# A change to a kernel

A Trainium2 kernel in Tile. Each change is traced through the code before it is run; then its result is given, and at the end why.

## The inputs

From the reference program:

~~~python
D_MODEL = 1024
BATCH = 1
SEQ = 256
DEPTH = 2
MLA_HEADS = 4
MLA_NOPE = 128
MLA_ROPE = 64
MLA_V = 128
MLA_Q_RANK = 384
MLA_KV_RANK = 256
ROPE_THETA = 10000.0
DIFF_HEADS = 4
DIFF_QK = 64
DIFF_V = 2 * DIFF_QK
MIX_WIDTH = MLA_HEADS * MLA_V + DIFF_HEADS * DIFF_V
IN_SIZES = (MLA_Q_RANK, MLA_KV_RANK, MLA_ROPE,
            DIFF_HEADS * 2 * DIFF_QK, DIFF_HEADS * 2 * DIFF_QK, DIFF_HEADS * DIFF_V)
IN_COLS = MLA_Q_RANK + MLA_KV_RANK + MLA_ROPE + 3 * DIFF_HEADS * 2 * DIFF_QK
NUM_BUCKETS = 32
MAX_DISTANCE = 128
D_FF_DENSE = 2816
N_EXPERTS = 8
TOP_K = 2
D_FF_EXPERT = 3584
N_DENSE = (DEPTH + 1) // 2
N_MOE = DEPTH // 2
DN_ALPHA = (2 * DEPTH) ** 0.25
DN_BETA = (8 * DEPTH) ** -0.25
BLOCK_Q = 128
kernel_name = "hybrid_mla_diffattn_deepnorm_moe"
_drawn_inputs = setup_inputs
def setup_inputs(seed: int = 0) -> dict:
    key = jax.random.key(seed)
    ks = jax.random.split(key, 24)
    def nrm(k, shape, scale):
        return jax.random.normal(k, shape, jnp.float32) * scale
    col_scale = jnp.concatenate([jnp.ones((IN_COLS - DIFF_HEADS * DIFF_V,), jnp.float32),
                                 jnp.full((DIFF_HEADS * DIFF_V,), DN_BETA, jnp.float32)])
    return {
        "x": nrm(ks[0], (BATCH, SEQ, D_MODEL), 1.0),
        "rel_bias": nrm(ks[1], (NUM_BUCKETS, DIFF_HEADS), 0.5),
        "w_in": nrm(ks[2], (DEPTH, D_MODEL, IN_COLS), D_MODEL ** -0.5) * col_scale,
        "mla_q_norm": 1.0 + nrm(ks[3], (DEPTH, MLA_Q_RANK), 0.02),
        "mla_kv_norm": 1.0 + nrm(ks[4], (DEPTH, MLA_KV_RANK), 0.02),
        "mla_w_uq": nrm(ks[5], (DEPTH, MLA_Q_RANK, MLA_HEADS * (MLA_NOPE + MLA_ROPE)), MLA_Q_RANK ** -0.5),
        "mla_w_uk": nrm(ks[6], (DEPTH, MLA_KV_RANK, MLA_HEADS * MLA_NOPE), MLA_KV_RANK ** -0.5),
        "mla_w_uv": nrm(ks[7], (DEPTH, MLA_KV_RANK, MLA_HEADS * MLA_V), MLA_KV_RANK ** -0.5 * DN_BETA),
        "diff_lambda": nrm(ks[8], (DEPTH, 4, DIFF_QK), 0.1),
        "diff_norm": 1.0 + nrm(ks[9], (DEPTH, DIFF_V), 0.02),
        "w_o": nrm(ks[10], (DEPTH, MIX_WIDTH, D_MODEL), MIX_WIDTH ** -0.5 * DN_BETA),
        "ln1_g": 1.0 + nrm(ks[11], (DEPTH, D_MODEL), 0.02),
        "ln1_b": nrm(ks[12], (DEPTH, D_MODEL), 0.02),
        "ln2_g": 1.0 + nrm(ks[13], (DEPTH, D_MODEL), 0.02),
        "ln2_b": nrm(ks[14], (DEPTH, D_MODEL), 0.02),
        "ffn_w_gate": nrm(ks[15], (N_DENSE, D_MODEL, D_FF_DENSE), D_MODEL ** -0.5 * DN_BETA),
        "ffn_w_up": nrm(ks[16], (N_DENSE, D_MODEL, D_FF_DENSE), D_MODEL ** -0.5 * DN_BETA),
        "ffn_w_down": nrm(ks[17], (N_DENSE, D_FF_DENSE, D_MODEL), D_FF_DENSE ** -0.5 * DN_BETA),
        "moe_router": nrm(ks[18], (N_MOE, D_MODEL, N_EXPERTS), D_MODEL ** -0.5),
        "moe_w_gate": nrm(ks[19], (N_MOE, N_EXPERTS, D_MODEL, D_FF_EXPERT), D_MODEL ** -0.5 * DN_BETA),
        "moe_w_up": nrm(ks[20], (N_MOE, N_EXPERTS, D_MODEL, D_FF_EXPERT), D_MODEL ** -0.5 * DN_BETA),
        "moe_w_down": nrm(ks[21], (N_MOE, N_EXPERTS, D_FF_EXPERT, D_MODEL), D_FF_EXPERT ** -0.5 * DN_BETA),
    }
def setup_inputs(seed=0):
    import zlib
    import numpy as np
    out = dict(_drawn_inputs(seed))
    spreads = {}
    factors = {'mla_q_norm': 8.0, 'mla_kv_norm': 8.0, 'diff_lambda': 4.604, 'diff_norm': 8.0}
    for name, (base, spread) in spreads.items():
        noise = np.random.default_rng([zlib.crc32(name.encode()), seed]).standard_normal(out[name].shape)
        drawn = base * np.exp(spread * noise) if base else spread * noise
        out[name] = __import__('jax').numpy.asarray(drawn.astype(out[name].dtype))
    for name, factor in factors.items():
        out[name] = (out[name] * factor).astype(out[name].dtype)
    return out
~~~

## The kernel

This version passes the check below. Parts that the changes do not touch are left out, as marked.

~~~python
import math
from contextlib import ExitStack
import numpy as np
import concourse.bass as bass
import concourse.bacc as bacc
import concourse.tile as tile
from concourse import mybir
from concourse.bass_utils import run_bass_kernel_spmd
from concourse.masks import make_identity
F32 = mybir.dt.float32
F32R = mybir.dt.float32r
BF16 = mybir.dt.bfloat16
I32 = mybir.dt.int32
AF = mybir.ActivationFunctionType
ALU = mybir.AluOpType
AX = mybir.AxisListType
PSUM = bass.MemoryType.PSUM
DRAM = bass.MemoryType.DRAM
P = 128
S = 256
D = 1024
KD = D // P
DEPTH = 2
HEADS = 4
NOPE, ROPE = 128, 64
QR, KVR = 384, 256
FF = 2816
E = 8
FE = 3584
RAW, RAW2 = 4, 3
NBUCKET = 32
MAXDIST = 128
ALPHA = (2 * DEPTH) ** 0.25
NEG = -1.0e30
C_KV, C_KR, C_DQ, C_DK, C_DV = 384, 640, 704, 1216, 1728
_INS = ['x', 'rel_bias', 'w_in', 'mla_q_norm', 'mla_kv_norm', 'mla_w_uq', 'mla_w_uk', 'mla_w_uv',
# ... lines 37 to 42 left out
    rope = np.stack([np.cos(ang), np.sin(ang)], axis=1).astype(f)
# ... lines 44 to 55 left out
def bcast(ap, n=P):
    return bass.AP(tensor=ap.tensor, offset=ap.offset, ap=[[0, n]] + [list(d) for d in ap.ap])
def body(ctx, nc, tc, a, out, n_experts=E):
    sync, act, dve, pool, pe = nc.sync, nc.scalar, nc.vector, nc.gpsimd, nc.tensor
    const = ctx.enter_context(tc.tile_pool(name="const", bufs=1))
    raw = ctx.enter_context(tc.tile_pool(name="raw", bufs=RAW))
    dram = ctx.enter_context(tc.tile_pool(name="dram", bufs=1, space=DRAM))
    ident = const.tile([P, P], F32, name="ident")
    make_identity(nc, ident)
    neghalf = const.tile([P, 8], F32, name="neghalf")
    pool.memset(neghalf, -0.5)
    x_sb = const.tile([P, 2, D], F32, name="x_sb")
    def load(ap, src):
        sync.dma_start(ap, src)
        return ap
    def piece(src, parts=1):
        k, n = src.shape[1], src.shape[2]
        t = raw.tile([P, 4096], F32, name="piece")
        v = t[:, :k * n].rearrange("p (a b) -> p a b", b=n)
        for i in range(parts):
            ks = slice(i * k // parts, (i + 1) * k // parts)
            load(v[:, ks], src[:, ks])
        return v
    def rows(ap):
        return ap.rearrange("(k p) f -> p k f", p=P)
    with tc.tile_pool(name="pre", bufs=1) as pre, \
            tc.tile_pool(name="split", bufs=4) as sp, \
            tc.tile_pool(name="work", bufs=1) as wk, \
            tc.tile_pool(name="ps_acc", bufs=4, space=PSUM) as ps_acc, \
            tc.tile_pool(name="ps_mm", bufs=2, space=PSUM) as ps_mm, \
            tc.tile_pool(name="ps_tr", bufs=2, space=PSUM) as ps_tr:
        for t in range(2):
            load(x_sb[:, t], a['x'][0, t * P:(t + 1) * P])
        rope = pre.tile([P, 2, 2, 32], F32, name="rope")
        buck = wk.tile([NBUCKET + 1, 2 * S], F32, name="cT0")
        relb = pre.tile([NBUCKET + 1, HEADS], F32, name="relb")
        lamp = wk.tile([P, DEPTH, 4, 64], F32, name="ropet")
        gq = pre.tile([P, DEPTH, 3], F32, name="gq")
        gkv = pre.tile([P, DEPTH, 2], F32, name="gkv")
        gd = pre.tile([P, DEPTH], F32, name="gd")
        bias = pre.tile([P, HEADS, S], F32, name="bias")
        mask = pre.tile([P, S], F32, name="mask")
        neglam = pre.tile([P, DEPTH], F32, name="neglam")
        pool.memset(relb, 1.0)
        pool.dma_start(relb[:NBUCKET], a['rel_bias'])
        pool.dma_start(buck, a['c_bucket'])
        pool.dma_start(lamp, bcast(a['diff_lambda']))
        pool.dma_start(rope, a['c_rope'].rearrange("(t p) c d -> p t c d", p=P))
        with nc.allow_non_contiguous_dma(reason="a few hundred norm weights"):
            pool.dma_start(gq, a['mla_q_norm'].rearrange("l (k p) -> p l k", p=P))
            pool.dma_start(gkv, a['mla_kv_norm'].rearrange("l (k p) -> p l k", p=P))
            pool.dma_start(gd, a['diff_norm'].rearrange("l p -> p l"))
# ... lines 108 to 110 left out
        def bias_tables():
            tabp = ps_tr.tile([P, 512], F32, name="tr")
            pe.matmul(tabp[:HEADS], relb, buck, start=True, stop=True)
            tab = wk.tile([HEADS, 2 * S], F32, name="cT1")
            dve.tensor_copy(tab, tabp[:HEADS])
            tabd = dram.tile([HEADS, 2 * S], F32, name="tabd")
            pool.dma_start(tabd, tab)
            shifted = wk.tile([P, HEADS, S], F32, name="aT0")
            pool.dma_start(shifted, bass.AP(tensor=tabd.tensor, offset=tabd.offset,
                                            ap=[[1, P], [2 * S, HEADS], [1, S]]))
            flip = wk.tile([P, P], F32, name="do")
            pool.memset(flip, 0.0)
            pool.affine_select(out=flip, in_=flip, compare_op=ALU.not_equal, fill=1.0, base=1 - P,
                               pattern=[[1, P]], channel_multiplier=1)
            for hp in range(2):
                fl = ps_tr.tile([P, 512], F32, name="tr")
                pe.matmul(fl, flip, shifted[:, 2 * hp:2 * hp + 2].rearrange("p h n -> p (h n)"),
                          start=True, stop=True)
                dve.tensor_copy(bias[:, 2 * hp:2 * hp + 2], fl.rearrange("p (h n) -> p h n", h=2))
            lam = wk.tile([P, DEPTH, 2], F32, name="ss")
            lprod = wk.tile([P, DEPTH * 2, 64], F32, name="krr")
            lv = lamp.rearrange("p l (c two) d -> p (l c) two d", two=2)
            dve.tensor_mul(lprod, lv[:, :, 0], lv[:, :, 1])
            dve.tensor_reduce(lam.rearrange("p l c -> p (l c)"), lprod, axis=AX.X, op=ALU.add)
            act.activation(lam, lam, AF.Exp)
            dve.tensor_sub(neglam, lam[:, :, 1], lam[:, :, 0])
            for l in range(DEPTH):
                li = 0.8 - 0.6 * math.exp(-0.3 * l)
                dve.tensor_scalar(neglam[:, l:l + 1], neglam[:, l:l + 1], -li, None, op0=ALU.add)
                dve.tensor_scalar(gd[:, l:l + 1], gd[:, l:l + 1], 1.0 - li, None, op0=ALU.mult)
        def split_into(h, lo, src):
            act.activation(h, src, AF.Copy)
            dve.tensor_sub(lo, src, h.bitcast(F32))
        def split(src):
            k, n = src.shape[1], src.shape[2]
            h = sp.tile([P, 1024], F32R, name="wh")
            lo = sp.tile([P, 1024], F32R, name="wl")
            hv = h[:, :k * n].rearrange("p (a b) -> p a b", b=n)
            lv = lo[:, :k * n].rearrange("p (a b) -> p a b", b=n)
            split_into(hv, lv, src)
            return hv, lv
        def mm3(ps, lt, rt, start, stop):
            pe.matmul(ps, lt[1], rt[0], start=start, stop=False)
            pe.matmul(ps, lt[0], rt[0], start=False, stop=False)
            pe.matmul(ps, lt[0], rt[1], start=False, stop=stop)
        def at(pair, *idx):
            return tuple(p[idx] for p in pair)
        ALL = slice(None)
        TS = [slice(t * P, (t + 1) * P) for t in range(2)]
        xT = [wk.tile([P, KD, S], F32R, name=n) for n in ("xTh", "xTl")]
        def to_xT(t):
            for q in range(2):
                tp = ps_tr.tile([P, 512], F32, name="tr")
                for j in range(4):
                    k = 4 * q + j
                    pe.transpose(tp[:, j * P:(j + 1) * P], x_sb[:, t, k * P:(k + 1) * P], ident)
                split_into(*at(xT, ALL, slice(4 * q, 4 * q + 4), TS[t]), tp.rearrange("p (k n) -> p k n", k=4))
        def power(dst, src, n):
            pool.tensor_tensor(dst, src, neghalf[:, :n], ALU.pow)
        def gain_bias(g, b, l):
            gt = wk.tile([P, D], F32, name="cT0")
            bt = wk.tile([P, D], F32, name="cT1")
            pool.dma_start(gt, bcast(a[g][l]))
            pool.dma_start(bt, bcast(a[b][l]))
            return gt, bt
        def layer_norm(t, gb, src):
            st = wk.tile([P, 2, 6], F32, name="st", bufs=2)
# ... lines 178 to 181 left out
            mv = wk.tile([P, 2], F32, name="mv", bufs=2)
            rs = wk.tile([P, 1], F32, name="rs", bufs=2)
# ... lines 184 to 191 left out
        def proj_T(pc, n, evac):
            for m in range(n):
                w = split(pc[:, :, m * P:(m + 1) * P])
                ps = ps_mm.tile([P, 512], F32, name="mm")
                for k in range(KD):
                    mm3(ps[:, :S], at(w, ALL, k), at(xT, ALL, k), k == 0, k == KD - 1)
                evac(m, ps[:, :S])
        def proj(pc, lT, kt, evac):
            ks, n = pc.shape[1], pc.shape[2]
            pss = [ps_acc.tile([P, 512], F32, name="acc") for _ in range(2)]
            for k0 in range(0, ks, 2):
                kn = min(2, ks - k0)
                w = split(pc[:, k0:k0 + kn])
                for k in range(k0, k0 + kn):
                    for t in range(2):
                        mm3(pss[t][:, :n], at(lT, ALL, kt + k, TS[t]), at(w, ALL, k - k0), k == 0, k == ks - 1)
            for t in range(2):
                evac(t, pss[t][:, :n])
        def copy_to(dst):
            return lambda i, ps: act.activation(dst[:, i], ps, AF.Copy)
        def out_proj(pss, lT, w, wk0, k, t, first, last):
            for hf in range(2):
                mm3(pss[t][hf], at(lT, ALL, k, TS[t]), at(w, ALL, wk0, slice(hf * 512, (hf + 1) * 512)), first, last)
        def mixer(l, begin):
# ... lines 216 to 222 left out
            pukv = raw.tile([P, 4096], F32, name="piece")
# ... lines 224 to 227 left out
            dv = pre.tile([P, 2, 512], F32, name="dv")
            wdv = [split(pdv[:, k:k + 2]) for k in range(0, KD, 2)]
            for t in range(2):
                begin(t)
                ps = ps_mm.tile([P, 512], F32, name="mm")
# ... lines 233 to 235 left out
            dqT = pre.tile([P, HEADS, S], F32, name="qT")
            dkT = pre.tile([P, HEADS, S], F32, name="kT")
            proj_T(pdq, HEADS, copy_to(dqT))
            if l == 0:
                bias_tables()
            proj_T(pdk, HEADS, copy_to(dkT))
            aT = [wk.tile([P, HEADS, S], F32, name=f"aT{kt}") for kt in range(2)]
            def transposed(src, dst, i):
                for kt in range(i + 1):
                    tp = ps_tr.tile([P, 512], F32, name="tr")
                    for h in range(HEADS):
                        pe.transpose(tp[:, h * P:(h + 1) * P], src[:, h, kt * P:(kt + 1) * P], ident)
                    act.activation(dst[kt][:, :, TS[i]], tp.rearrange("p (h n) -> p h n", h=HEADS), AF.Copy)
            def softmax(L, n, kn):
                nm = wk.tile([P, 8], F32, name="nm", bufs=2)
                sm = wk.tile([P, 8], F32, name="sm", bufs=2)
                dve.tensor_reduce(nm[:, :n], L[:, :n, :kn], axis=AX.X, op=ALU.max, negate=True)
                for j in range(n):
                    act.activation(L[:, j, :kn], L[:, j, :kn], AF.Exp, bias=nm[:, j:j + 1], accum_out=sm[:, j:j + 1])
                dve.reciprocal(sm[:, :n], sm[:, :n])
                return sm
            diff_L = []
            for i in range(2):
                kn = (i + 1) * P
                off = (1 - i) * P
                L = wk.tile([P, 8, kn], F32, name=f"L{i}")
                for hp in range(2):
                    pss = [ps_mm.tile([P, 512], F32, name="mm") for _ in range(2)]
                    for hh in range(2):
                        for c in range(2):
                            h, cs = 2 * hp + hh, slice(c * 64, (c + 1) * 64)
                            pe.matmul(pss[c][:, hh * S:hh * S + kn], dqT[cs, h, TS[i]], dkT[cs, h, :kn],
                                      start=True, stop=True)
                    for c in range(2):
                        dve.scalar_tensor_tensor(
                            L[:, 4 * c + 2 * hp:4 * c + 2 * hp + 2, :kn],
                            pss[c].rearrange("p (h n) -> p h n", h=2)[:, :, :kn], 0.125,
                            bias[:, 2 * hp:2 * hp + 2, off:off + kn], op0=ALU.mult, op1=ALU.add)
                sm = softmax(L, 8, kn)
                dve.tensor_scalar(sm[:, 4:8], sm[:, 4:8], neglam[:, l:l + 1], None, op0=ALU.mult)
                for h in range(HEADS):
                    dve.tensor_scalar(L[:, 4 + h, :kn], L[:, 4 + h, :kn], sm[:, 4 + h:5 + h], None, op0=ALU.mult)
                    dve.scalar_tensor_tensor(L[:, h, :kn], L[:, h, :kn], sm[:, h:h + 1], L[:, 4 + h, :kn],
                                             op0=ALU.mult, op1=ALU.add)
                diff_L.append(L)
            cT = [wk.tile([P, 5, S], F32, name=f"cT{j}").bitcast(F32R) for j in range(2)]
            cq = wk.tile([P, 2, QR], F32, name="cq")
            ck = wk.tile([P, 2, KVR + ROPE], F32, name="ck")
            ss = wk.tile([P, 4], F32, name="ss")
            krT = pre.tile([P, S], F32, name="krT")
            junk = wk.tile([P, 512], BF16, name="junk")
            def rotate(dst, src, t, n):
                c = rope[:, t, 0].unsqueeze(1).to_broadcast([P, n, 32])
                s = rope[:, t, 1].unsqueeze(1).to_broadcast([P, n, 32])
                tmp = wk.tile([P, 4, 2, 32], F32, name="ropet")
                sv = src.rearrange("p n (two d) -> p n two d", two=2)
                dv_ = dst.rearrange("p n (two d) -> p n two d", two=2)
                for hf in range(2):
                    dve.tensor_mul(dv_[:, :, hf], sv[:, :, hf], c)
                    dve.tensor_mul(tmp[:, :n, hf], sv[:, :, 1 - hf], s)
                dve.tensor_sub(dv_[:, :, 0], dv_[:, :, 0], tmp[:, :n, 0])
                dve.tensor_add(dv_[:, :, 1], dv_[:, :, 1], tmp[:, :n, 1])
            def ev_cq(t, ps):
                dve.tensor_copy(cq[:, t], ps)
                act.activation(junk[:, :QR], cq[:, t], AF.Square, accum_out=ss[:, t:t + 1])
            def ev_ck(t, ps):
                dve.tensor_copy(ck[:, t], ps)
                act.activation(junk[:, :KVR], ck[:, t, :KVR], AF.Square, accum_out=ss[:, 2 + t:3 + t])
            proj(pcq, xT, 0, ev_cq)
            proj(pkv, xT, 0, ev_ck)
            dve.tensor_scalar(ss[:, :2], ss[:, :2], 1.0 / QR, 1e-6, op0=ALU.mult, op1=ALU.add)
            dve.tensor_scalar(ss[:, 2:], ss[:, 2:], 1.0 / KVR, 1e-6, op0=ALU.mult, op1=ALU.add)
            power(ss, ss, 4)
            krr = wk.tile([P, 2, 2, 64], F32, name="krr")
            for t in range(2):
                dve.tensor_scalar(cq[:, t], cq[:, t], ss[:, t:t + 1], None, op0=ALU.mult)
                dve.tensor_scalar(ck[:, t, :KVR], ck[:, t, :KVR], ss[:, 2 + t:3 + t], None, op0=ALU.mult)
                for j0, n, src, g in ((0, 3, cq, gq), (3, 2, ck, gkv)):
                    tp = ps_tr.tile([P, 512], F32, name="tr")
                    for j in range(n):
                        pe.transpose(tp[:, j * P:(j + 1) * P], src[:, t, j * P:(j + 1) * P], ident)
                    for j in range(n):
                        gj = g[:, l, j:j + 1]
                        act.activation(cT[0][:, j0 + j, TS[t]], tp[:, j * P:(j + 1) * P], AF.Copy, scale=gj)
                        dve.scalar_tensor_tensor(cT[1][:, j0 + j, TS[t]], tp[:, j * P:(j + 1) * P], gj,
                                                 cT[0][:, j0 + j, TS[t]].bitcast(F32), op0=ALU.mult, op1=ALU.subtract)
                rotate(krr[:, t, 0:1], ck[:, t, KVR:].unsqueeze(1), t, 1)
                dve.tensor_copy(krr[:, t, 1], krr[:, t, 0])
                tp = ps_tr.tile([P, 512], F32, name="tr")
                pe.transpose(tp[:, :P], krr[:, t].rearrange("p a b -> p (a b)"), ident)
                dve.tensor_copy(krT[:, TS[t]], tp[:, :P])
            mT = [wk.tile([P, KD, S], F32R, name=n) for n in ("mTh", "mTl")]
            for i in range(2):
                transposed(diff_L[i], aT, i)
                ps = ps_acc.tile([P, 512], F32, name="acc")
                for h in range(HEADS):
                    hs = slice(h * P, (h + 1) * P)
                    for kt in range(i + 1):
                        pe.matmul(ps[:, hs], aT[kt][:, h, TS[i]], dv[:, kt, hs], start=kt == 0, stop=kt == i)
                o = wk.tile([P, HEADS, P], F32, name="do")
                dve.tensor_copy(o.rearrange("p h d -> p (h d)"), ps)
                sq = wk.tile([P, 4], F32, name="sq", bufs=2)
                for h in range(HEADS):
                    act.activation(junk[:, :P], o[:, h], AF.Square, accum_out=sq[:, h:h + 1])
                dve.tensor_scalar(sq, sq, 1.0 / P, 1e-5, op0=ALU.mult, op1=ALU.add)
                power(sq, sq, 4)
                for h in range(HEADS):
                    dve.tensor_scalar(o[:, h], o[:, h], sq[:, h:h + 1], None, op0=ALU.mult)
                tp = ps_tr.tile([P, 512], F32, name="tr")
                for h in range(HEADS):
                    pe.transpose(tp[:, h * P:(h + 1) * P], o[:, h], ident)
                tv = tp.rearrange("p (h n) -> p h n", h=HEADS)
                act.activation(mT[0][:, 4:, TS[i]], tv, AF.Copy, scale=gd[:, l:l + 1])
                dve.scalar_tensor_tensor(mT[1][:, 4:, TS[i]], tv, gd[:, l:l + 1], mT[0][:, 4:, TS[i]].bitcast(F32),
                                         op0=ALU.mult, op1=ALU.subtract)
            qnT = pre.tile([P, HEADS, S], F32, name="qT")
            qrT = pre.tile([P, 2, S], F32, name="qrT")
            knT = pre.tile([P, HEADS, S], F32, name="kT")
            v = pre.tile([P, 2, 512], F32, name="v")
            for h in range(HEADS):
                w = split(puq[:, :, h * 192:h * 192 + P])
                ps = ps_mm.tile([P, 512], F32, name="mm")
# ... lines 358 to 360 left out
            wr = [sp.tile([P, 1024], F32R, name=n)[:, :768].rearrange("p (k h d) -> p k h d", k=3, h=HEADS)
# ... lines 362 to 365 left out
            for t in range(2):
                ps = ps_acc.tile([P, 512], F32, name="acc")
# ... lines 368 to 370 left out
                qr = wk.tile([P, HEADS, 64], F32, name="qr")
                rotate(qr, ps[:, :S].rearrange("p (h d) -> p h d", h=HEADS), t, HEADS)
                tp = ps_tr.tile([P, 512], F32, name="tr")
# ... lines 374 to 378 left out
            for h in range(HEADS):
                hs = slice(h * P, (h + 1) * P)
                ps = ps_mm.tile([P, 512], F32, name="mm")
# ... lines 382 to 385 left out
            mla_L = []
            for i in range(2):
                kn = (i + 1) * P
                off = (1 - i) * P
                L = diff_L[i][:, 4:]
                pss = [ps_mm.tile([P, 512], F32, name="mm") for _ in range(2)]
# ... lines 392 to 405 left out
                sm = softmax(L, 4, kn)
                for h in range(HEADS):
                    dve.tensor_scalar(L[:, h, :kn], L[:, h, :kn], sm[:, h:h + 1], None, op0=ALU.mult)
                mla_L.append(L)
            gb = gain_bias('ln1_g', 'ln1_b', l)
            pss = [[ps_acc.tile([P, 512], F32, name="acc") for _ in range(2)] for _ in range(2)]
# ... lines 412 to 415 left out
            for i in range(2):
                transposed(mla_L[i], aT, i)
                ps = ps_mm.tile([P, 512], F32, name="mm")
# ... lines 419 to 427 left out
            def finish(t):
                layer_norm(t, gb, pss[t])
                to_xT(t)
            return finish
        def dense_ffn(l, begin):
# ... lines 433 to 437 left out
            for c0, cn in chunks:
# ... lines 439 to 441 left out
                hT = [wk.tile([P, 4, S], F32, name=f"aT{j}").bitcast(F32R) for j in range(2)]
                if c0 == 0:
                    w = [[split(p_[:, k:k + 4]) for k in (0, 4)] for p_ in pc]
                    for t in range(2):
                        begin(t)
                        ps = ps_mm.tile([P, 512], F32, name="mm")
                        for m in range(2):
                            for k in range(KD):
                                mm3(ps[:, m * S:(m + 1) * S], at(xT, ALL, k, TS[t]), at(w[m][k // 4], ALL, k % 4),
                                    k == 0, k == KD - 1)
                        sg = wk.tile([P, S], F32, name="sg", bufs=2)
                        act.activation(sg, ps[:, :S], AF.Silu)
                        dve.tensor_mul(sg, sg, ps[:, S:])
                        tp = ps_tr.tile([P, 512], F32, name="tr")
# ... lines 456 to 458 left out
                    pss = [[ps_acc.tile([P, 512], F32, name="acc") for _ in range(2)] for _ in range(2)]
                else:
                    for j in range(cn):
                        ps = ps_mm.tile([P, 512], F32, name="mm")
# ... lines 463 to 466 left out
                        sg = wk.tile([P, S], F32, name="sg", bufs=2)
# ... lines 468 to 480 left out
            def finish(t):
                layer_norm(t, gb, pss[t])
                to_xT(t)
# ... lines 484 to 490 left out
def moe(ctx, nc, tc, a, out, raw, x_sb, ident, neghalf, n_experts):
    sync, act, dve, pool, pe = nc.sync, nc.scalar, nc.vector, nc.gpsimd, nc.tensor
    mc = ctx.enter_context(tc.tile_pool(name="mconst", bufs=1))
    sp = ctx.enter_context(tc.tile_pool(name="msplit", bufs=4))
    wk = ctx.enter_context(tc.tile_pool(name="mwork", bufs=2))
    raw2 = ctx.enter_context(tc.tile_pool(name="raw2", bufs=RAW2))
    ps_g = ctx.enter_context(tc.tile_pool(name="ps_g", bufs=1, space=PSUM))
    ps_y = ctx.enter_context(tc.tile_pool(name="ps_y", bufs=1, space=PSUM))
    ps_t = ctx.enter_context(tc.tile_pool(name="ps_t", bufs=2, space=PSUM))
    rt = mc.tile([P, KD, E], F32, name="rt")
    pool.dma_start(rt, a['moe_router'][0].rearrange("(k p) e -> p k e", p=P))
    iota = mc.tile([P, S], F32, name="iota")
    pool.iota(iota, pattern=[[1, S]], base=0, channel_multiplier=0, allow_small_or_imprecise_dtypes=True)
    iota4 = mc.tile([P, 4, 32], F32, name="iota4")
    pool.iota(iota4, pattern=[[0, 4], [1, 32]], base=P, channel_multiplier=0, allow_small_or_imprecise_dtypes=True)
    tri = mc.tile([P, 2, P], BF16, name="tri")
# ... lines 507 to 509 left out
    low = mc.tile([P, E, E], F32, name="low")
# ... lines 511 to 513 left out
    def split_into(h, lo, src):
        act.activation(h, src, AF.Copy)
        dve.tensor_sub(lo, src, h.bitcast(F32))
    xT = raw2.tile([P, 4096], F32, name="piece")[:, :KD * S].rearrange("p (k n) -> p k n", k=KD)
    for t in range(2):
        for q in range(2):
            tp = ps_t.tile([P, 512], F32, name="tp")
# ... lines 521 to 529 left out
    lg = mc.tile([P, 2, E], F32, name="lg")
    for t in range(2):
        ps = ps_t.tile([P, 512], F32, name="tp")
# ... lines 533 to 535 left out
    cmp = mc.tile([P, 2, E, E], F32, name="cmp")
    eq = mc.tile([P, 2, E, E], F32, name="eq")
    rank = mc.tile([P, 2, E], F32, name="rank")
    maskf = mc.tile([P, 2, E], F32, name="maskf")
    maskb = mc.tile([P, 2, E], BF16, name="maskb")
    gate = mc.tile([P, 2, E], F32, name="gate")
    nv = mc.tile([P, 4], F32, name="nv")
# ... lines 543 to 552 left out
    ps = ps_t.tile([P, 512], F32, name="tp")
# ... lines 554 to 558 left out
    pos = mc.tile([P, 2, E], F32, name="pos")
    dve.tensor_copy(pos.rearrange("p t e -> p (t e)"), ps[:, :2 * E])
    cnti = mc.tile([P, E], I32, name="cnti")
# ... lines 562 to 571 left out
    acc = mc.tile([P, 2, D], F32, name="acc")
    for t in range(2):
        dve.tensor_scalar(acc[:, t], x_sb[:, t], ALPHA, None, op0=ALU.mult)
    NC = FE // 512
    xg2 = mc.tile([P, KD, P], F32, name="xg2")
    h2 = mc.tile([P, 512], F32, name="h2")
    hT2 = mc.tile([P, 512], F32, name="hT2")
    y2 = [ps_y.tile([P, 512], F32, name=f"y2{m}") for m in range(2)]
    def gather(e, off, store):
        oh = wk.tile([P, 2, P], F32, name="oh", bufs=1)
# ... lines 582 to 584 left out
        for q in range(2):
            tp = ps_t.tile([P, 512], F32, name="tp")
# ... lines 587 to 592 left out
    def start(e):
        xg = [wk.tile([P, KD, P], F32R, name=n) for n in ("xgh", "xgl")]
        gather(e, 0, lambda ks, tp: split_into(xg[0][:, ks], xg[1][:, ks], tp))
        return xg, weights_back(e, iota[:, :P])
    def weights_back(e, slots, name="sc", bufs=2):
        so = wk.tile([P, 2, P], F32, name="so", bufs=1)
        tp = ps_t.tile([P, 512], F32, name="tp")
        for t in range(2):
            dve.tensor_scalar(so[:, t], slots, pos[:, t, e:e + 1], gate[:, t, e:e + 1],
                              op0=ALU.is_equal, op1=ALU.mult)
            pe.transpose(tp[:, t * P:(t + 1) * P], so[:, t], ident)
        sc = wk.tile([P, S], F32, name=name, bufs=bufs)
        act.activation(sc, tp[:, :S], AF.Copy)
        return sc
    turn = [0]
    def load(src):
        t = (raw if turn[0] % (RAW + RAW2) < RAW else raw2).tile([P, 4096], F32, name="piece")
        turn[0] += 1
        v = t.rearrange("p (a b) -> p a b", b=src.shape[2])
        sync.dma_start(v, src)
        return v
    def split(src, n):
        h = sp.tile([P, 1024], F32R, name="wh")
        lo = sp.tile([P, 1024], F32R, name="wl")
        hv = h.rearrange("p (a b) -> p a b", b=n)
        lv = lo.rearrange("p (a b) -> p a b", b=n)
        split_into(hv, lv, src)
        return hv, lv
    def mm3(ps, lt, rt, start, stop):
        pe.matmul(ps, lt[1], rt[0], start=start, stop=False)
        pe.matmul(ps, lt[0], rt[0], start=False, stop=False)
        pe.matmul(ps, lt[0], rt[1], start=False, stop=stop)
    def up(w, xg, between):
        ps = [ps_g.tile([P, 512], F32, name=f"gu{m}") for m in range(2)]
        sg = wk.tile([P, 512], F32, name="sg", bufs=1)
        h = wk.tile([P, 512], F32, name="h")
# ... lines 629 to 638 left out
    def turned(h):
        tp = ps_t.tile([P, 512], F32, name="tp")
        for j in range(4):
            pe.transpose(tp[:, j * P:(j + 1) * P], h[:, j * P:(j + 1) * P], ident)
        hT = [wk.tile([P, 512], F32R, name=n, bufs=1) for n in ("hTh", "hTl")]
        split_into(hT[0], hT[1], tp)
        return hT
    def down(c, w, hT, y):
        for j in range(4):
            s = split(w[:, j:j + 1], D)
            js = slice(j * P, (j + 1) * P)
            for hf in range(2):
                hs = slice(hf * 512, (hf + 1) * 512)
                mm3(y[hf], (hT[0][:, js], hT[1][:, js]), (s[0][:, 0, hs], s[1][:, 0, hs]),
                    c == 0 and j == 0, c == NC - 1 and j == 3)
    def scatter(sc, y):
        ysb = wk.tile([P, 2, 512], F32, name="ysb", bufs=1)
        act.activation(ysb[:, 0], y[0], AF.Copy)
        dve.tensor_copy(ysb[:, 1], y[1])
        for t in range(2):
            for hf in range(2):
                ps = ps_t.tile([P, 512], F32, name="tp")
                pe.matmul(ps, sc[:, t * P:(t + 1) * P], ysb[:, hf], start=True, stop=True)
                o = acc[:, t, hf * 512:(hf + 1) * 512]
                dve.tensor_add(o, o, ps)
    def up2(w, few):
        ps = [ps_t.tile([P, 512], F32, name="tp") for m in range(2)]
# ... lines 666 to 676 left out
    def down2(c, w, few):
        n = 1 if few else 4
        tp = ps_t.tile([P, 512], F32, name="tp")
# ... lines 680 to 682 left out
        for hf in range(2):
# ... lines 684 to 709 left out
    for e in range(n_experts):
# ... lines 711 to 714 left out
        y = [ps_y.tile([P, 512], F32, name=f"y{m}") for m in range(2)]
# ... lines 716 to 730 left out
    g = sp.tile([P, D], F32, name="wh")
    b = sp.tile([P, D], F32, name="wl")
    pool.dma_start(g, bcast(a['ln2_g'][1]))
    pool.dma_start(b, bcast(a['ln2_b'][1]))
    for t in range(2):
        st = wk.tile([P, 2, 6], F32, name="st")
        mv = wk.tile([P, 2], F32, name="mv")
        rs = wk.tile([P, 1], F32, name="rs")
        for hf in range(2):
# ... lines 740 to 746 left out
def kernel(**inputs):
    nc = bacc.Bacc("TRN2", target_bir_lowering=False, num_devices=1)
    arrays, aps = {}, {}
    given = {name: np.ascontiguousarray(inputs[name]) for name in _INS}
    for name, v in {**given, **constants()}.items():
        arrays[f"in_{name}_dram"] = v
        aps[name] = nc.dram_tensor(f"in_{name}_dram", v.shape, mybir.dt.from_np(v.dtype), kind="ExternalInput").ap()
    out = nc.dram_tensor("out_0_dram", (1, S, D), F32, kind="ExternalOutput").ap()
    with tile.TileContext(nc) as tc, ExitStack() as ctx:
        body(ctx, nc, tc, aps, out)
    r = run_bass_kernel_spmd(nc, [arrays], core_ids=[0])
    return r.results[0]["out_0_dram"]
~~~

## The check

Each version is built for the chip and then run in the instruction-level simulator with its race detector on. The run must end, and the outputs must be finite and agree with the reference within bounds. A version can fail by a data race, a semaphore race, a deadlock, NaN or inf, wrong values, a read of memory that it has not written, or a refusal by the build. The simulator fills memory that was never written with NaN and refuses most reads of bytes that still belong to an earlier tile. Tile gives a tile its slot at its first write; tiles of one tag take their slots in the order in which the code first writes them, while other ready work may be reordered; a deadlock over slots is found when the kernel is built.

## Change 1, to the kernel above

~~~diff
--- before.py
+++ after.py
@@ -86,10 +86,11 @@
             tc.tile_pool(name="ps_tr", bufs=2, space=PSUM) as ps_tr:
         for t in range(2):
             load(x_sb[:, t], a['x'][0, t * P:(t + 1) * P])
+        early = act
         rope = pre.tile([P, 2, 2, 32], F32, name="rope")
         buck = wk.tile([NBUCKET + 1, 2 * S], F32, name="cT0")
         relb = pre.tile([NBUCKET + 1, HEADS], F32, name="relb")
-        lamp = wk.tile([P, DEPTH, 4, 64], F32, name="ropet")
+        lamp = wk.tile([P, DEPTH, 4, 64], F32, name="aT1")
         gq = pre.tile([P, DEPTH, 3], F32, name="gq")
         gkv = pre.tile([P, DEPTH, 2], F32, name="gkv")
         gd = pre.tile([P, DEPTH], F32, name="gd")
@@ -97,14 +98,14 @@
         mask = pre.tile([P, S], F32, name="mask")
         neglam = pre.tile([P, DEPTH], F32, name="neglam")
         pool.memset(relb, 1.0)
-        pool.dma_start(relb[:NBUCKET], a['rel_bias'])
-        pool.dma_start(buck, a['c_bucket'])
-        pool.dma_start(lamp, bcast(a['diff_lambda']))
-        pool.dma_start(rope, a['c_rope'].rearrange("(t p) c d -> p t c d", p=P))
+        early.dma_start(relb[:NBUCKET], a['rel_bias'])
+        early.dma_start(buck, a['c_bucket'])
+        early.dma_start(lamp, bcast(a['diff_lambda']))
+        early.dma_start(rope, a['c_rope'].rearrange("(t p) c d -> p t c d", p=P))
         with nc.allow_non_contiguous_dma(reason="a few hundred norm weights"):
-            pool.dma_start(gq, a['mla_q_norm'].rearrange("l (k p) -> p l k", p=P))
-            pool.dma_start(gkv, a['mla_kv_norm'].rearrange("l (k p) -> p l k", p=P))
-            pool.dma_start(gd, a['diff_norm'].rearrange("l p -> p l"))
+            early.dma_start(gq, a['mla_q_norm'].rearrange("l (k p) -> p l k", p=P))
+            early.dma_start(gkv, a['mla_kv_norm'].rearrange("l (k p) -> p l k", p=P))
+            early.dma_start(gd, a['diff_norm'].rearrange("l p -> p l"))
         pool.memset(mask, 0.0)
         pool.affine_select(out=mask[:, P:], in_=mask[:, P:], compare_op=ALU.is_ge, fill=NEG, base=0,
                            pattern=[[-1, P]], channel_multiplier=1)
@@ -128,7 +129,7 @@
                           start=True, stop=True)
                 dve.tensor_copy(bias[:, 2 * hp:2 * hp + 2], fl.rearrange("p (h n) -> p h n", h=2))
             lam = wk.tile([P, DEPTH, 2], F32, name="ss")
-            lprod = wk.tile([P, DEPTH * 2, 64], F32, name="krr")
+            lprod = wk.tile([P, DEPTH * 2, 64], F32, name="ropet")
             lv = lamp.rearrange("p l (c two) d -> p (l c) two d", two=2)
             dve.tensor_mul(lprod, lv[:, :, 0], lv[:, :, 1])
             dve.tensor_reduce(lam.rearrange("p l c -> p (l c)"), lprod, axis=AX.X, op=ALU.add)
@@ -149,6 +150,17 @@
             lv = lo[:, :k * n].rearrange("p (a b) -> p a b", b=n)
             split_into(hv, lv, src)
             return hv, lv
+        UNITS = ["qT", "kT", "v", "L0", "L1a", "L1b", "cq", "rk"]
+        def unit(name):
+            return wk.tile([P, 1024], F32, name=name)
+        def split_units(srcs):
+            out_ = []
+            for i, src in enumerate(srcs):
+                pair = [unit(UNITS[2 * i + j])[:, :].rearrange("p (a b) -> p a b", b=src.shape[2]).bitcast(F32R)
+                        for j in range(2)]
+                split_into(*pair, src)
+                out_.append(tuple(pair))
+            return out_
         def mm3(ps, lt, rt, start, stop):
             pe.matmul(ps, lt[1], rt[0], start=start, stop=False)
             pe.matmul(ps, lt[0], rt[0], start=False, stop=False)
@@ -226,64 +238,22 @@
             w_o = rows(a['w_o'][l])
             pwo = {1: piece(w_o[:, 4:8]), 0: piece(w_o[:, 0:4])}
             dv = pre.tile([P, 2, 512], F32, name="dv")
-            wdv = [split(pdv[:, k:k + 2]) for k in range(0, KD, 2)]
+            wdv = split_units([pdv[:, k:k + 2] for k in range(0, KD, 2)])
             for t in range(2):
                 begin(t)
                 ps = ps_mm.tile([P, 512], F32, name="mm")
                 for k in range(KD):
                     mm3(ps, at(xT, ALL, k, TS[t]), at(wdv[k // 2], ALL, k % 2), k == 0, k == KD - 1)
                 act.activation(dv[:, t], ps, AF.Copy)
-            dqT = pre.tile([P, HEADS, S], F32, name="qT")
-            dkT = pre.tile([P, HEADS, S], F32, name="kT")
-            proj_T(pdq, HEADS, copy_to(dqT))
             if l == 0:
                 bias_tables()
-            proj_T(pdk, HEADS, copy_to(dkT))
-            aT = [wk.tile([P, HEADS, S], F32, name=f"aT{kt}") for kt in range(2)]
-            def transposed(src, dst, i):
-                for kt in range(i + 1):
-                    tp = ps_tr.tile([P, 512], F32, name="tr")
-                    for h in range(HEADS):
-                        pe.transpose(tp[:, h * P:(h + 1) * P], src[:, h, kt * P:(kt + 1) * P], ident)
-                    act.activation(dst[kt][:, :, TS[i]], tp.rearrange("p (h n) -> p h n", h=HEADS), AF.Copy)
-            def softmax(L, n, kn):
-                nm = wk.tile([P, 8], F32, name="nm", bufs=2)
-                sm = wk.tile([P, 8], F32, name="sm", bufs=2)
-                dve.tensor_reduce(nm[:, :n], L[:, :n, :kn], axis=AX.X, op=ALU.max, negate=True)
-                for j in range(n):
-                    act.activation(L[:, j, :kn], L[:, j, :kn], AF.Exp, bias=nm[:, j:j + 1], accum_out=sm[:, j:j + 1])
-                dve.reciprocal(sm[:, :n], sm[:, :n])
-                return sm
-            diff_L = []
-            for i in range(2):
-                kn = (i + 1) * P
-                off = (1 - i) * P
-                L = wk.tile([P, 8, kn], F32, name=f"L{i}")
-                for hp in range(2):
-                    pss = [ps_mm.tile([P, 512], F32, name="mm") for _ in range(2)]
-                    for hh in range(2):
-                        for c in range(2):
-                            h, cs = 2 * hp + hh, slice(c * 64, (c + 1) * 64)
-                            pe.matmul(pss[c][:, hh * S:hh * S + kn], dqT[cs, h, TS[i]], dkT[cs, h, :kn],
-                                      start=True, stop=True)
-                    for c in range(2):
-                        dve.scalar_tensor_tensor(
-                            L[:, 4 * c + 2 * hp:4 * c + 2 * hp + 2, :kn],
-                            pss[c].rearrange("p (h n) -> p h n", h=2)[:, :, :kn], 0.125,
-                            bias[:, 2 * hp:2 * hp + 2, off:off + kn], op0=ALU.mult, op1=ALU.add)
-                sm = softmax(L, 8, kn)
-                dve.tensor_scalar(sm[:, 4:8], sm[:, 4:8], neglam[:, l:l + 1], None, op0=ALU.mult)
-                for h in range(HEADS):
-                    dve.tensor_scalar(L[:, 4 + h, :kn], L[:, 4 + h, :kn], sm[:, 4 + h:5 + h], None, op0=ALU.mult)
-                    dve.scalar_tensor_tensor(L[:, h, :kn], L[:, h, :kn], sm[:, h:h + 1], L[:, 4 + h, :kn],
-                                             op0=ALU.mult, op1=ALU.add)
-                diff_L.append(L)
             cT = [wk.tile([P, 5, S], F32, name=f"cT{j}").bitcast(F32R) for j in range(2)]
-            cq = wk.tile([P, 2, QR], F32, name="cq")
-            ck = wk.tile([P, 2, KVR + ROPE], F32, name="ck")
+            cq = unit("cq")[:, :2 * QR].rearrange("p (t n) -> p t n", t=2)
+            ck = wk.tile([P, 2, KVR], F32, name="ck")
             ss = wk.tile([P, 4], F32, name="ss")
-            krT = pre.tile([P, S], F32, name="krT")
-            junk = wk.tile([P, 512], BF16, name="junk")
+            rk = unit("rk")
+            qrT = rk[:, :512].rearrange("p (j n) -> p j n", j=2)
+            krT = rk[:, 512:768]
             def rotate(dst, src, t, n):
                 c = rope[:, t, 0].unsqueeze(1).to_broadcast([P, n, 32])
                 s = rope[:, t, 1].unsqueeze(1).to_broadcast([P, n, 32])
@@ -295,21 +265,21 @@
                     dve.tensor_mul(tmp[:, :n, hf], sv[:, :, 1 - hf], s)
                 dve.tensor_sub(dv_[:, :, 0], dv_[:, :, 0], tmp[:, :n, 0])
                 dve.tensor_add(dv_[:, :, 1], dv_[:, :, 1], tmp[:, :n, 1])
-            def ev_cq(t, ps):
-                dve.tensor_copy(cq[:, t], ps)
-                act.activation(junk[:, :QR], cq[:, t], AF.Square, accum_out=ss[:, t:t + 1])
-            def ev_ck(t, ps):
-                dve.tensor_copy(ck[:, t], ps)
-                act.activation(junk[:, :KVR], ck[:, t, :KVR], AF.Square, accum_out=ss[:, 2 + t:3 + t])
-            proj(pcq, xT, 0, ev_cq)
-            proj(pkv, xT, 0, ev_ck)
+            raw_c = [None] * 4
+            def square_sum(i0, dst, n):
+                def f(t, ps):
+                    raw_c[i0 + t] = ps
+                    act.activation(dst[:, t, :n], ps[:, :n], AF.Square, accum_out=ss[:, i0 + t:i0 + t + 1])
+                return f
+            proj(pkv, xT, 0, square_sum(2, ck, KVR))
+            proj(pcq, xT, 0, square_sum(0, cq, QR))
             dve.tensor_scalar(ss[:, :2], ss[:, :2], 1.0 / QR, 1e-6, op0=ALU.mult, op1=ALU.add)
             dve.tensor_scalar(ss[:, 2:], ss[:, 2:], 1.0 / KVR, 1e-6, op0=ALU.mult, op1=ALU.add)
             power(ss, ss, 4)
-            krr = wk.tile([P, 2, 2, 64], F32, name="krr")
+            krr = wk.tile([P, 2, 2, 64], F32, name="qr")
             for t in range(2):
-                dve.tensor_scalar(cq[:, t], cq[:, t], ss[:, t:t + 1], None, op0=ALU.mult)
-                dve.tensor_scalar(ck[:, t, :KVR], ck[:, t, :KVR], ss[:, 2 + t:3 + t], None, op0=ALU.mult)
+                dve.tensor_scalar(cq[:, t], raw_c[t], ss[:, t:t + 1], None, op0=ALU.mult)
+                dve.tensor_scalar(ck[:, t, :KVR], raw_c[2 + t][:, :KVR], ss[:, 2 + t:3 + t], None, op0=ALU.mult)
                 for j0, n, src, g in ((0, 3, cq, gq), (3, 2, ck, gkv)):
                     tp = ps_tr.tile([P, 512], F32, name="tr")
                     for j in range(n):
@@ -319,39 +289,62 @@
                         act.activation(cT[0][:, j0 + j, TS[t]], tp[:, j * P:(j + 1) * P], AF.Copy, scale=gj)
                         dve.scalar_tensor_tensor(cT[1][:, j0 + j, TS[t]], tp[:, j * P:(j + 1) * P], gj,
                                                  cT[0][:, j0 + j, TS[t]].bitcast(F32), op0=ALU.mult, op1=ALU.subtract)
-                rotate(krr[:, t, 0:1], ck[:, t, KVR:].unsqueeze(1), t, 1)
+                rotate(krr[:, t, 0:1], raw_c[2 + t][:, KVR:].unsqueeze(1), t, 1)
                 dve.tensor_copy(krr[:, t, 1], krr[:, t, 0])
                 tp = ps_tr.tile([P, 512], F32, name="tr")
                 pe.transpose(tp[:, :P], krr[:, t].rearrange("p a b -> p (a b)"), ident)
                 dve.tensor_copy(krT[:, TS[t]], tp[:, :P])
-            mT = [wk.tile([P, KD, S], F32R, name=n) for n in ("mTh", "mTl")]
+            dqT = unit("qT").rearrange("p (h n) -> p h n", h=HEADS)
+            dkT = unit("kT").rearrange("p (h n) -> p h n", h=HEADS)
+            proj_T(pdq, HEADS, copy_to(dqT))
+            proj_T(pdk, HEADS, copy_to(dkT))
+            aT = [wk.tile([P, HEADS, S], F32, name=f"aT{kt}") for kt in range(2)]
+            def transposed(src, dst, i):
+                for kt in range(i + 1):
+                    tp = ps_tr.tile([P, 512], F32, name="tr")
+                    for h in range(HEADS):
+                        pe.transpose(tp[:, h * P:(h + 1) * P], src[:, h, kt * P:(kt + 1) * P], ident)
+                    act.activation(dst[kt][:, :, TS[i]], tp.rearrange("p (h n) -> p h n", h=HEADS), AF.Copy)
+            def softmax(L):
+                nm = wk.tile([P, 4], F32, name="nm", bufs=4)
+                sm = wk.tile([P, 4], F32, name="sm", bufs=4)
+                dve.tensor_reduce(nm, L, axis=AX.X, op=ALU.max, negate=True)
+                for h in range(HEADS):
+                    act.activation(L[:, h], L[:, h], AF.Exp, bias=nm[:, h:h + 1], accum_out=sm[:, h:h + 1])
+                dve.reciprocal(sm, sm)
+                return sm
+            diff_L = []
             for i in range(2):
-                transposed(diff_L[i], aT, i)
-                ps = ps_acc.tile([P, 512], F32, name="acc")
+                kn = (i + 1) * P
+                off = (1 - i) * P
+                if i == 0:
+                    L0 = unit("L0").rearrange("p (c h n) -> p c h n", c=2, h=HEADS)
+                    L = [L0[:, c] for c in range(2)]
+                else:
+                    L = [unit(n).rearrange("p (h n) -> p h n", h=HEADS) for n in ("L1a", "L1b")]
+                for hp in range(2):
+                    pss = [ps_mm.tile([P, 512], F32, name="mm") for _ in range(2)]
+                    for hh in range(2):
+                        for c in range(2):
+                            h, cs = 2 * hp + hh, slice(c * 64, (c + 1) * 64)
+                            pe.matmul(pss[c][:, hh * S:hh * S + kn], dqT[cs, h, TS[i]], dkT[cs, h, :kn],
+                                      start=True, stop=True)
+                    for c in range(2):
+                        dve.scalar_tensor_tensor(
+                            L[c][:, 2 * hp:2 * hp + 2],
+                            pss[c].rearrange("p (h n) -> p h n", h=2)[:, :, :kn], 0.125,
+                            bias[:, 2 * hp:2 * hp + 2, off:off + kn], op0=ALU.mult, op1=ALU.add)
+                s1, s0 = softmax(L[1]), softmax(L[0])
+                dve.tensor_scalar(s1, s1, neglam[:, l:l + 1], None, op0=ALU.mult)
                 for h in range(HEADS):
-                    hs = slice(h * P, (h + 1) * P)
-                    for kt in range(i + 1):
-                        pe.matmul(ps[:, hs], aT[kt][:, h, TS[i]], dv[:, kt, hs], start=kt == 0, stop=kt == i)
-                o = wk.tile([P, HEADS, P], F32, name="do")
-                dve.tensor_copy(o.rearrange("p h d -> p (h d)"), ps)
-                sq = wk.tile([P, 4], F32, name="sq", bufs=2)
-                for h in range(HEADS):
-                    act.activation(junk[:, :P], o[:, h], AF.Square, accum_out=sq[:, h:h + 1])
-                dve.tensor_scalar(sq, sq, 1.0 / P, 1e-5, op0=ALU.mult, op1=ALU.add)
-                power(sq, sq, 4)
-                for h in range(HEADS):
-                    dve.tensor_scalar(o[:, h], o[:, h], sq[:, h:h + 1], None, op0=ALU.mult)
-                tp = ps_tr.tile([P, 512], F32, name="tr")
-                for h in range(HEADS):
-                    pe.transpose(tp[:, h * P:(h + 1) * P], o[:, h], ident)
-                tv = tp.rearrange("p (h n) -> p h n", h=HEADS)
-                act.activation(mT[0][:, 4:, TS[i]], tv, AF.Copy, scale=gd[:, l:l + 1])
-                dve.scalar_tensor_tensor(mT[1][:, 4:, TS[i]], tv, gd[:, l:l + 1], mT[0][:, 4:, TS[i]].bitcast(F32),
-                                         op0=ALU.mult, op1=ALU.subtract)
-            qnT = pre.tile([P, HEADS, S], F32, name="qT")
-            qrT = pre.tile([P, 2, S], F32, name="qrT")
-            knT = pre.tile([P, HEADS, S], F32, name="kT")
-            v = pre.tile([P, 2, 512], F32, name="v")
+                    hs = slice(h, h + 1)
+                    dve.tensor_scalar(L[1][:, h], L[1][:, h], s1[:, hs], None, op0=ALU.mult)
+                    dve.scalar_tensor_tensor(L[0][:, h], L[0][:, h], s0[:, hs], L[1][:, h],
+                                             op0=ALU.mult, op1=ALU.add)
+                diff_L.append(L)
+            qnT = unit("qT").rearrange("p (h n) -> p h n", h=HEADS)
+            knT = unit("kT").rearrange("p (h n) -> p h n", h=HEADS)
+            v = unit("v").rearrange("p (t n) -> p t n", t=2)
             for h in range(HEADS):
                 w = split(puq[:, :, h * 192:h * 192 + P])
                 ps = ps_mm.tile([P, 512], F32, name="mm")
@@ -383,11 +376,35 @@
                     mm3(ps[:, :S], at(w, ALL, k, hs), at(cT, ALL, 3 + k), k == 0, k == 1)
                 act.activation(knT[:, h], ps[:, :S], AF.Copy)
             proj(puv, cT, 3, copy_to(v))
+            mT = [wk.tile([P, KD, S], F32R, name=n) for n in ("mTh", "mTl")]
+            for i in range(2):
+                transposed(diff_L[i][0], aT, i)
+                ps = ps_acc.tile([P, 512], F32, name="acc")
+                for h in range(HEADS):
+                    hs = slice(h * P, (h + 1) * P)
+                    for kt in range(i + 1):
+                        pe.matmul(ps[:, hs], aT[kt][:, h, TS[i]], dv[:, kt, hs], start=kt == 0, stop=kt == i)
+                o = wk.tile([P, HEADS, P], F32, name="do")
+                pv = ps.rearrange("p (h d) -> p h d", h=HEADS)
+                sq = wk.tile([P, 4], F32, name="sq", bufs=2)
+                for h in range(HEADS):
+                    act.activation(o[:, h], pv[:, h], AF.Square, accum_out=sq[:, h:h + 1])
+                dve.tensor_scalar(sq, sq, 1.0 / P, 1e-5, op0=ALU.mult, op1=ALU.add)
+                power(sq, sq, 4)
+                for h in range(HEADS):
+                    dve.tensor_scalar(o[:, h], pv[:, h], sq[:, h:h + 1], None, op0=ALU.mult)
+                tp = ps_tr.tile([P, 512], F32, name="tr")
+                for h in range(HEADS):
+                    pe.transpose(tp[:, h * P:(h + 1) * P], o[:, h], ident)
+                tv = tp.rearrange("p (h n) -> p h n", h=HEADS)
+                act.activation(mT[0][:, 4:, TS[i]], tv, AF.Copy, scale=gd[:, l:l + 1])
+                dve.scalar_tensor_tensor(mT[1][:, 4:, TS[i]], tv, gd[:, l:l + 1], mT[0][:, 4:, TS[i]].bitcast(F32),
+                                         op0=ALU.mult, op1=ALU.subtract)
             mla_L = []
             for i in range(2):
                 kn = (i + 1) * P
                 off = (1 - i) * P
-                L = diff_L[i][:, 4:]
+                L = diff_L[i][1]
                 pss = [ps_mm.tile([P, 512], F32, name="mm") for _ in range(2)]
                 for hp in range(2):
                     os = [pss[hh][:, hp * S:hp * S + kn] for hh in range(2)]
@@ -403,9 +420,9 @@
                         pss[hh].rearrange("p (h n) -> p h n", h=2)[:, :, :kn],
                         (NOPE + ROPE) ** -0.5, mask[:, off:off + kn].unsqueeze(1).to_broadcast([P, 2, kn]),
                         op0=ALU.mult, op1=ALU.add)
-                sm = softmax(L, 4, kn)
+                sm = softmax(L)
                 for h in range(HEADS):
-                    dve.tensor_scalar(L[:, h, :kn], L[:, h, :kn], sm[:, h:h + 1], None, op0=ALU.mult)
+                    dve.tensor_scalar(L[:, h], L[:, h], sm[:, h:h + 1], None, op0=ALU.mult)
                 mla_L.append(L)
             gb = gain_bias('ln1_g', 'ln1_b', l)
             pss = [[ps_acc.tile([P, 512], F32, name="acc") for _ in range(2)] for _ in range(2)]
@@ -441,13 +458,13 @@
                 pd = piece(wd[:, c0:c0 + cn])
                 hT = [wk.tile([P, 4, S], F32, name=f"aT{j}").bitcast(F32R) for j in range(2)]
                 if c0 == 0:
-                    w = [[split(p_[:, k:k + 4]) for k in (0, 4)] for p_ in pc]
+                    w = split_units([p_[:, k:k + 4] for p_ in pc for k in (0, 4)])
                     for t in range(2):
                         begin(t)
                         ps = ps_mm.tile([P, 512], F32, name="mm")
                         for m in range(2):
                             for k in range(KD):
-                                mm3(ps[:, m * S:(m + 1) * S], at(xT, ALL, k, TS[t]), at(w[m][k // 4], ALL, k % 4),
+                                mm3(ps[:, m * S:(m + 1) * S], at(xT, ALL, k, TS[t]), at(w[2 * m + k // 4], ALL, k % 4),
                                     k == 0, k == KD - 1)
                         sg = wk.tile([P, S], F32, name="sg", bufs=2)
                         act.activation(sg, ps[:, :S], AF.Silu)
~~~

### Trace

1. Hunks in order.
 - Startup: `early = act`; seven loads move from the pool queue to ScalarE's; `lamp` moves from tag `ropet` to `aT1`.
 - `bias_tables`: `lprod` moves from `krr` to `ropet`.
 - New `UNITS`, `unit`, `split_units`: eight one-buffer tags of [P,1024] F32 in `wk`.
 - Mixer: `wdv` goes into units; `cq`, `qrT`, `krT`, `dqT`, `dkT`, logits, `qnT`, `knT`, `v` become unit views; `junk` goes; the latent projections move ahead of dq/dk and stay in PSUM as `raw_c`; the differential output moves after `proj(puv, ...)`; `softmax` loses its size arguments.
 - MLA: `L = diff_L[i][1]`.
 - Dense: `w` comes from `split_units`, indexed `w[2 * m + k // 4]`.

2. Are the ScalarE-queue loads legal? The Trainium skill ties casting and accumulating DMAs to GpSimd. The weights and gains are float32 into F32 tiles, and `rope` is built with `.astype(f)`. The definitions of `f` and `c_bucket` are among the left-out constants, so their dtype is not visible. `gq` has 128 partitions of six separate elements, far below the 65,535 descriptors per engine. `pool.memset(relb, 1.0)` and `early.dma_start(relb[:NBUCKET], ...)` overlap on two queues, but both write one tile, so Tile orders them with a semaphore.

3. Renamed setup tags. `lamp` is 512 floats in an `aT1` slot of 1024, first written before `aT[1]`, and last read by `dve.tensor_mul(lprod, ...)` in `bias_tables()`, which the code places before any `transposed`. `lprod` is 256 floats, like `tmp` in `rotate`, and is done before the first `rotate`. `buck` (`cT0`), `tab` (`cT1`) and `lam` (`ss`) are finished inside `bias_tables`, ahead of `cT` and `ss`. No tag waits on a later user.

4. `split_units` shapes. Mixer: `src` is [P,2,512], so the view is a=2, b=512, 1024 elements exactly. Trip i=0 takes `qT`,`kT`; i=1 `v`,`L0`; i=3 `cq`,`rk`: eight names for four sources. Dense: `p_[:, k:k + 4]` must be [P,4,256], since `ps[:, m * S:(m + 1) * S]` takes 256 columns; 1024 again. The list order for `p_`, then k in (0, 4), gives index 0,1 for m=0 and 2,3 for m=1, which `2 * m + k // 4` picks. The construction of `pc` is left out; the old `w[m]` with `range(2)` indicates two entries. Operands are F32R views written as F32R by `split_into`, the form that `cT` already uses.

5. Unit lifetimes. In layer 0, `wdv` fills all eight; its last readers are the dv matmuls at t=1. Next are `cq` (square output), `rk` (krT), then `dqT`, `dkT`, then L0, L1a, L1b. `qnT` follows the logits of both i, the last readers of `dqT`; `knT` likewise. `v` is written by `copy_to(v)` after `wdv[1]` is done. Dense writes its units after the mixer's `mla_L`, `v`, `qnT`, `rk` readers. In layer 1, `wdv` waits only for the dense first-chunk matmuls, which precede it. Every reuse waits on earlier code.

6. Does keeping `raw_c` exhaust the accumulators? `proj(pkv)` takes two `acc` buffers and `proj(pcq)` two; the pool has four. In layer 1 the previous layer's four are consumed by `begin(0)` and `begin(1)`, ahead of these. The next `acc` allocation is the query-rope loop, after the two scaling trips. Those trips need `ss`, then `power`, then `tr` and `qr` buffers, none of which needs an `acc`. No cycle appears.

7. `raw_c` contents. `square_sum(2, ck, KVR)` stores indices 2 and 3; `square_sum(0, cq, QR)` stores 0 and 1. The squares land in `ck`/`cq` and are then overwritten by `dve.tensor_scalar(cq[:, t], raw_c[t], ...)`, with 384 columns on both sides, and 256 for `ck`. The rope part is `raw_c[2 + t][:, KVR:]`, 64 columns of the 320 that the old `ck[:, t]` copy received. `rotate` pairs this one PSUM tensor with SBUF `rope`, within the Trainium skill's limit of one PSUM tensor input for VectorE. The DVE reads follow `ss`, which ScalarE's reads of the same banks produced, so they do not collide.

8. Weight pieces now have another consumption order with four `raw` slots: can a load wait for ever? The piece order is left out. If it follows the old consumption (dv, dq, dk, cq, kv, then uq), the fifth, kv, needs one release, and `pdv` is released by `split_units`. Then kv and cq run, dq and dk follow, and the rest load as slots free. A trap would need kv or cq sixth or later; nothing printed shows that.

9. Logits and softmax. For i=0, `L0[:, c]` is [P,4,128]; for i=1 each unit is [P,4,256]. `nm` and `sm` [P,4] match the reduction. `s1` is scaled by `neglam`, L[1] by `s1`, then L[0] becomes L[0]*s0 + L[1]: the old formula. The MLA logits overwrite L[1] after that read, while `transposed(diff_L[i][0], ...)` reads other bytes. With i=0 only kt=0 is transposed, so no unwritten column is reached.

10. `rk`: `qrT` is columns 0–511 and `krT` 512–767, disjoint; both keep their old shapes. `krT` is written in the latent loop and `qrT` in the left-out rope lines, before the MLA logits. Columns 768–1023 have no visible reader.

11. Differential output. `o` first receives squares, with sums in `sq`; then `dve.tensor_scalar(o[:, h], pv[:, h], ...)` rewrites all four heads from `ps`. Between them stand `sq` and `power`, so Tile has a dependency through `sq` as well as through `o`. `ps` is one `acc`, released before `pss` asks for four. `mT` is written here and read by the later projections. `dv` lies in `pre` untouched, and `krr` in tag `qr` is 256 floats, finished before `qr`.

12. Space. Out go 15 KiB of `pre` (qT, kT, qrT, v, krT), 12 of L0/L1, 3 of cq, 1 of krr, 1 of junk, 0.5 from ck and 1 from ropet. In come 32 KiB of units. The total falls by about 1.5 KiB, with `nm`/`sm` padding minor.

13. Forecast. No certain fault is met. The riskiest new access is VectorE's late read of `raw_c` in four held banks, closed by four `acc` buffers and no further `acc` allocation until both trips are done. The remaining doubts are the unseen piece order, with a deadlock as the alternative, and the dtype of `c_bucket`. The version should pass.

Verdict before the run: it passes the check (chance of passing: 86 in 100).

### Result

The version passed the check.

## Why change 1 passed

A near version deadlocked:

~~~text
DeadlockException: Deadlock detected!
Tile cT0_235 (needed by I-387, InstActivation from kernel.py::287) is waiting for a slot of tag 'cT0' (without tag= or offset=, a tile's tag is its name) of pool 'work' (bufs=1); all of that tag's slots are held by cT0_92.
Tile tr_408 (needed by I-409, InstMatmult from kernel.py::293) is waiting for a slot of tag 'tr' (without tag= or offset=, a tile's tag is its name) of pool 'ps_tr' (bufs=2); all of that tag's slots are held by tr_383, tr_393.
[cut]
~~~

From that version to this one:

~~~diff
--- before.py
+++ after.py
@@ -246,4 +246,6 @@
                     mm3(ps, at(xT, ALL, k, TS[t]), at(wdv[k // 2], ALL, k % 2), k == 0, k == KD - 1)
                 act.activation(dv[:, t], ps, AF.Copy)
+            if l == 0:
+                bias_tables()
             cT = [wk.tile([P, 5, S], F32, name=f"cT{j}").bitcast(F32R) for j in range(2)]
             cq = unit("cq")[:, :2 * QR].rearrange("p (t n) -> p t n", t=2)
@@ -296,6 +298,4 @@
             dkT = unit("kT").rearrange("p (h n) -> p h n", h=HEADS)
             proj_T(pdq, HEADS, copy_to(dqT))
-            if l == 0:
-                bias_tables()
             proj_T(pdk, HEADS, copy_to(dkT))
             aT = [wk.tile([P, HEADS, S], F32, name=f"aT{kt}") for kt in range(2)]
~~~

The place that could most easily have broken is the call `bias_tables()`. `buck` holds tag `cT0` (`bufs=1`) from its load until its only reader, `pe.matmul(tabp[:HEADS], relb, buck, ...)`, and `tabp` itself needs a `tr` slot. This change moves the latent projections, and with them the first writes of `cT[0]`, ahead of dq and dk. The call must therefore stand before them, as it does.

The near version called it after `proj_T(pdq, ...)`. There `act.activation(cT[0][:, j0 + j, TS[t]], ...)` waits for `cT0`, held by `cT0_92`, likely `buck`. The two `tr` slots hold `tr_383` and `tr_393`, likely the transposed cq and ck, which only the blocked `cT` writes would release. `tr_408`, likely for the `krr` transpose, waits behind them. `tabp` comes later still in tag `tr`, so `buck` is never read and never released.

The deciding rule comes from the check's text: tiles of one tag are first written in code order. The part of the message shown gives the waits for `cT0` and `tr`; the link back through `tabp` is read from the code. In the kernel before the change the call stood before `cT` too, between the dq and dk projections.

On a chip. No chip run of this version is shown, and a pass in the simulator leaves that open.

The trace in hindsight. Step 3 decided it: `buck`, `tab` and `lam` are "finished inside `bias_tables`, ahead of `cT` and `ss`", exactly what the near version broke.

Step 7 is loose at "The DVE reads follow `ss`": the two scaling reads take `ss`, but `rotate`'s reads of `raw_c[2 + t][:, KVR:]` do not take it; Tile's same-bank tracking orders those.

Step 12 recounts correctly: 33.5 KiB out, 32 in.

Steps 2 (`c_bucket`'s dtype), 4 (`pc`), 8 (piece order) and 10 (rope lines) rested on left-out lines. The pass settles these doubts for the simulator. Step 13 named `raw_c` as the riskiest access rather than the `cT0` slot.

To carry over. When projections are moved ahead of a setup routine that reads a tile sharing a one-buffer tag, check that neither the tile's last reader nor the PSUM slot that reader needs waits behind work that itself waits for the tag's next first write.
